# A change to a kernel

A Trainium2 kernel in Tile for eight cores. Each change is traced through the code before it is run; then its result is given, and at the end why.

## The inputs

From the reference program:

~~~python
D_MODEL = 1024
BATCH = 1
SEQ = 256
DEPTH = 2
N_A_LAYERS = max(1, DEPTH // 2)
N_B_LAYERS = DEPTH - N_A_LAYERS
D_RNN = D_MODEL
N_RG_BLOCKS = 8
RG_BW = D_RNN // N_RG_BLOCKS
CONV_WIDTH = 4
RG_C = 8.0
N_HEADS = 8
HEAD_DIM = 128
D_ATTN = N_HEADS * HEAD_DIM
MOBA_BLOCK = 256
MOBA_TOPK = 3
Q_CHUNK = 64
ROPE_THETA = 10000.0
EPS = 1e-6
NEG_INF = -1e30
kernel_name = "hawk_moba_yoco_hybrid"
_drawn_inputs = setup_float32
def setup_float32(seed: int = 0) -> dict:
    key = jax.random.key(0)
    ks = jax.random.split(key, 24)
    f32 = jnp.float32
    nA, nB = N_A_LAYERS, N_B_LAYERS
    def nrm(k, shape, scale):
        return jax.random.normal(k, shape, f32) * scale
    x = jax.random.normal(ks[0], (BATCH, SEQ, D_MODEL), f32)
    a_norm = 1.0 + nrm(ks[1], (nA, D_MODEL), 0.02)
    a_in_w = nrm(ks[2], (nA, D_MODEL, 2 * D_RNN), D_MODEL ** -0.5)
    a_conv_w = nrm(ks[3], (nA, CONV_WIDTH, D_RNN), CONV_WIDTH ** -0.5)
    a_conv_b = nrm(ks[4], (nA, D_RNN), 0.02)
    a_r_w = nrm(ks[5], (nA, N_RG_BLOCKS, RG_BW, RG_BW), RG_BW ** -0.5)
    a_r_b = nrm(ks[6], (nA, D_RNN), 0.02)
    a_i_w = nrm(ks[7], (nA, N_RG_BLOCKS, RG_BW, RG_BW), RG_BW ** -0.5)
    a_i_b = nrm(ks[8], (nA, D_RNN), 0.02)
    a_c = jax.random.uniform(ks[9], (nA, D_RNN), f32, 0.9, 0.999)
    a_base = a_c ** (1.0 / RG_C)
    a_lambda = jnp.log(a_base) - jnp.log1p(-a_base)
    a_out_w = nrm(ks[10], (nA, D_RNN, D_MODEL), D_RNN ** -0.5)
    kv_norm = 1.0 + nrm(ks[11], (D_MODEL,), 0.02)
    kv_w = nrm(ks[12], (D_MODEL, 2 * D_ATTN), D_MODEL ** -0.5)
    k_norm = 1.0 + nrm(ks[13], (HEAD_DIM,), 0.02)
    b_norm = 1.0 + nrm(ks[14], (nB, D_MODEL), 0.02)
    b_in_w = nrm(ks[15], (nB, D_MODEL, 2 * D_ATTN), D_MODEL ** -0.5)
    q_norm = 1.0 + nrm(ks[16], (nB, HEAD_DIM), 0.02)
    b_out_w = nrm(ks[17], (nB, D_ATTN, D_MODEL), D_ATTN ** -0.5)
    return {"x": x, "a_norm": a_norm, "a_in_w": a_in_w, "a_conv_w": a_conv_w, "a_conv_b": a_conv_b,
            "a_r_w": a_r_w, "a_r_b": a_r_b, "a_i_w": a_i_w, "a_i_b": a_i_b, "a_lambda": a_lambda,
            "a_out_w": a_out_w, "kv_norm": kv_norm, "kv_w": kv_w, "k_norm": k_norm,
            "b_norm": b_norm, "b_in_w": b_in_w, "q_norm": q_norm, "b_out_w": b_out_w}
def setup_float32(seed=0):
    import zlib
    import numpy as np
    out = dict(_drawn_inputs(seed))
    spreads = {}
    factors = {'a_norm': 6.02,
     'a_r_b': 8.0,
     'a_i_b': 8.0,
     'kv_norm': 8.0,
     'k_norm': 8.0,
     'b_norm': 8.0,
     'q_norm': 8.0}
    for name, (base, spread) in spreads.items():
        noise = np.random.default_rng([zlib.crc32(name.encode()), seed]).standard_normal(out[name].shape)
        drawn = base * np.exp(spread * noise) if base else spread * noise
        out[name] = __import__('jax').numpy.asarray(drawn.astype(out[name].dtype))
    for name, factor in factors.items():
        out[name] = (out[name] * factor).astype(out[name].dtype)
    return out
def setup_inputs():
    return {k: jnp.asarray(v).astype(jnp.bfloat16) for k, v in setup_float32(0).items()}
~~~

## The kernel

This version passes the check below. Lines that stand in the diff are not repeated here, as marked.

~~~python
import math
import numpy as np
import concourse.bass as bass
from concourse import mybir
BF = mybir.dt.bfloat16
HF = mybir.dt.float16
F32 = mybir.dt.float32
AF = mybir.ActivationFunctionType
ALU = mybir.AluOpType
P = 128
EPS = 1e-6
NEG = -1e30
RG_C = 8.0
SYNC = mybir.DependencyInfo(mybir.DependencyClass.Sync, mybir.DependencyReason.DATA)
def input_shard_spec():
    c = ("core_a", "core_b", "hbm")
    return {
        "a_conv_w": (None, None, c),
        "a_conv_b": (None, c),
        "a_r_w": (None, c, None, None),
        "a_r_b": (None, c),
        "a_i_w": (None, c, None, None),
        "a_i_b": (None, c),
        "a_lambda": (None, c),
        "a_out_w": (None, None, c),
        "b_out_w": (None, None, c),
    }
def rope_table():
    half = 64
    inv = 10000.0 ** (-np.arange(half, dtype=np.float32) / np.float32(half))
    ang = inv[:, None].astype(np.float32) * np.arange(256, dtype=np.float32)[None, :]
    ang = np.concatenate([ang, ang], axis=0)
    return np.stack([np.cos(ang), np.sin(ang)], axis=1).astype(np.float32)
def kernel(tc, ins, outs):
# ... lines 35 to 126 stand in the diff
    x2g = [st([P, 8, P], HF, f"x2g{t}") for t in range(2)]
    og = [st([P, P], HF, f"og{t}") for t in range(2)]
    ogg = [st([P, 8, P], HF, f"ogg{t}") for t in range(2)]
# ... lines 130 to 135 stand in the diff
        def gather(i, dst, src):
            inc = cc.remote_dma_broadcast_einops(
# ... lines 138 to 219 stand in the diff
        ti = st([P, 256], F32, "ti")
        tg = st([P, 2, P], F32, "tg")
# ... lines 222 to 230 stand in the diff
        V.tensor_tensor(w[:], a[:], a[:], ALU.mult)
        V.scalar_tensor_tensor(w[:], w[:], 1.0, tl[:], ALU.add, ALU.mult)
        for t in range(2):
            tt = slice(t * P, (t + 1) * P)
            S.activation(w[:, tt], w[:, tt], AF.Sqrt, scale=1.0 / 16)
        S.preload_act_table_set("natural_log_exp_and_others")
# ... lines 237 to 249 stand in the diff
            V.tensor_tensor_scan(
                hs[:, tt], a[:, tt], bt[:, tt],
                0.0 if t == 0 else hs[:, t * P - 1 : t * P], ALU.mult, ALU.add,
# ... lines 253 to 376 stand in the diff
                out[0, t * P : (t + 1) * P, :], obg[t][:].rearrange("p k n -> p (k n)")
            )
~~~

## The check

Each version is built for the chip and then run in the instruction-level simulator with its race detector on. The run must end, and the outputs must be finite and agree with the reference within bounds. A version can fail by a data race, a semaphore race, a deadlock, NaN or inf, wrong values, a read of memory that it has not written, or a refusal by the build. The simulator fills memory that was never written with NaN and refuses most reads of bytes that still belong to an earlier tile. Tile gives a tile its slot at its first write; tiles of one tag take their slots in the order in which the code first writes them, while other ready work may be reordered; a deadlock over slots is found when the kernel is built.

## Change 1, to the kernel above

~~~diff
--- before.py
+++ after.py
@@ -35,92 +35,17 @@
     nc = tc.nc
     tab_d = nc.inline_tensor(rope_table(), name="rope_tab")
     with tc.tile_pool(name="sb", bufs=1) as sb, tc.tile_pool(
-        name="ps", bufs=7, space=bass.MemoryType.PSUM
-    ) as pp, tc.tile_pool(name="psw", bufs=1, space=bass.MemoryType.PSUM) as pw:
+        name="ps", bufs=1, space=bass.MemoryType.PSUM
+    ) as pp:
         with tc.manual_schedule():
-            body(tc, nc, ins, outs[0], tab_d, sb, pp, pw)
-def body(tc, nc, ins, out, tab_d, sb, pp, pw):
-    def ps(shape, dt=F32):
-        return pp.tile(shape, dt, name="ps", tag="ps")
+            body(tc, nc, ins, outs[0], tab_d, sb, pp)
+def body(tc, nc, ins, out, tab_d, sb, pp):
+    def ps(bank, shape, dt=F32):
+        return pp.tile(shape, dt, name="ps_" + bank, tag=bank)
     def st(shape, dt, name):
         return sb.tile(shape, dt, name=name)
     V, S, G, PE, SY = nc.vector, nc.scalar, nc.gpsimd, nc.tensor, nc.sync
     x = ins["x"]
-    xt = [st([P, 1024], BF, f"x{t}") for t in range(2)]
-    wA = st([P, 2, 8, P], BF, "wA")
-    prmA = st([8, P], BF, "prmA")
-    prmB = st([8, P], BF, "prmB")
-    prmC = st([18, P], BF, "prmC")
-    rw = st([P, 2, P], BF, "rw")
-    SY.dma_start(xt[0][:], x[0, 0:P, :])
-    S.dma_start(prmA[:], ins["a_norm"][0].rearrange("(k p) -> k p", p=P))
-    SY.dma_start(xt[1][:], x[0, P : 2 * P, :])
-    SY.dma_start(prmB[0:4], ins["a_conv_w"][0])
-    acol = S.partition_id() * P
-    wa_src = ins["a_in_w"][0].rearrange("(k p) n -> p k n", p=P)
-    S.dma_start(wA[:, 0], wa_src[:, :, bass.ds(acol, P)])
-    SY.dma_start(rw[:, 0], ins["a_r_w"][0, 0])
-    SY.dma_start(rw[:, 1], ins["a_i_w"][0, 0])
-    for row, nm in ((4, "a_lambda"), (5, "a_r_b"), (6, "a_i_b"), (7, "a_conv_b")):
-        SY.dma_start(prmB[row : row + 1], ins[nm][:, :])
-    S.dma_start(wA[:, 1], wa_src[:, :, bass.ds(acol + 1024, P)])
-    S.preload_act_table_set("softplus")
-    col = SY.partition_id() * P
-    xc = st([P, 2, P], BF, "xc")
-    SY.dma_start(prmC[0:8], ins["kv_norm"].rearrange("(k p) -> k p", p=P))
-    SY.dma_start(prmC[8:16], ins["b_norm"][0].rearrange("(k p) -> k p", p=P))
-    SY.dma_start(prmC[16:17], ins["k_norm"][:].unsqueeze(0))
-    SY.dma_start(prmC[17:18], ins["q_norm"][:, :])
-    SY.dma_start(xc[:], x[0].rearrange("(t p) d -> p t d", p=P)[:, :, bass.ds(col, P)])
-    wAo = st([P, 8, P], BF, "wAo")
-    SY.dma_start(wAo[:], ins["a_out_w"][0].rearrange("(k p) n -> p k n", p=P))
-    W4r = st([P, 4, 8, P], BF, "W4r")
-    W4 = st([P, 4, 8, P], HF, "W4")
-    kv_src = ins["kv_w"].rearrange("(k p) n -> p k n", p=P)
-    b_src = ins["b_in_w"][0].rearrange("(k p) n -> p k n", p=P)
-    tab = st([P, 2, 256], F32, "tab")
-    SY.dma_start(W4r[:, 0], kv_src[:, :, bass.ds(col, P)])
-    SY.dma_start(tab[:], tab_d[:, :, :])
-    SY.dma_start(W4r[:, 1], b_src[:, :, bass.ds(col, P)])
-    ident = st([P, P], BF, "ident")
-    mask = st([P, P], BF, "mask")
-    rot = st([P, P], BF, "rot")
-    idh = st([P, P], HF, "idh")
-    ones = st([P, P], BF, "ones")
-    onef = st([P, 1], F32, "onef")
-    epsb = st([P, 1], F32, "epsb")
-    mhalf = st([P, 2], F32, "mhalf")
-    xbn = st([P, 4 + 256], HF, "xbn")
-    wrm = st([P, 512], BF, "wrm")
-    V.memset(ones[:], 1.0)
-    V.memset(wrm[:], 0.0)
-    V.memset(onef[:], 1.0)
-    V.memset(epsb[:], EPS)
-    V.memset(mhalf[:], -0.5)
-    V.memset(xbn[:, 0:4], 0.0)
-    G.memset(ident[:], 0.0)
-    G.affine_select(
-        ident[:], ident[:], pattern=[[-1, P]], base=0, channel_multiplier=1,
-        compare_op=ALU.not_equal, fill=1.0,
-    )
-    G.memset(mask[:], 0.0)
-    G.affine_select(
-        mask[:], mask[:], pattern=[[-1, P]], base=0, channel_multiplier=1,
-        compare_op=ALU.is_ge, fill=NEG,
-    )
-    G.memset(rot[:], 0.0)
-    G.affine_select(
-        rot[:], rot[:], pattern=[[-1, P]], base=-64, channel_multiplier=1,
-        compare_op=ALU.not_equal, fill=-1.0,
-    )
-    G.affine_select(
-        rot[:], rot[:], pattern=[[-1, P]], base=64, channel_multiplier=1,
-        compare_op=ALU.not_equal, fill=1.0,
-    )
-    wps = pw.tile([P, 512], F32, name="wps")
-    def warm(n, w=512):
-        for _ in range(n):
-            PE.matmul(wps[:, 0:w], ones[:], wrm[:, 0:w], start=True, stop=True)
     y = [st([P, P], HF, f"y{t}") for t in range(2)]
     yg = [st([P, 8, P], HF, f"yg{t}") for t in range(2)]
     x2b = [st([P, P], HF, f"x2b{t}") for t in range(2)]
@@ -130,6 +55,30 @@
     ob = [st([P, P], BF, f"ob{t}") for t in range(2)]
     obg = [st([P, 8, P], BF, f"obg{t}") for t in range(2)]
     bufs = yg + x2g + ogg + obg
+    xt = [st([P, 1024], BF, f"x{t}") for t in range(2)]
+    wA = st([P, 2, 8, P], BF, "wA")
+    prmA = st([8, P], BF, "prmA")
+    prmB = st([8, P], BF, "prmB")
+    prmC = st([18, P], BF, "prmC")
+    rw = st([P, 2, P], BF, "rw")
+    xc = st([P, 2, P], BF, "xc")
+    wAo = st([P, 8, P], BF, "wAo")
+    wBo = st([P, 8, P], BF, "wBo")
+    W4r = st([P, 4, 8, P], BF, "W4r")
+    W4 = st([P, 4, 8, P], HF, "W4")
+    tab = st([P, 2, 256], F32, "tab")
+    wa_src = ins["a_in_w"][0].rearrange("(k p) n -> p k n", p=P)
+    kv_src = ins["kv_w"].rearrange("(k p) n -> p k n", p=P)
+    b_src = ins["b_in_w"][0].rearrange("(k p) n -> p k n", p=P)
+    ident = st([P, P], BF, "ident")
+    mask = st([P, P], BF, "mask")
+    rot = st([P, P], BF, "rot")
+    idh = st([P, P], HF, "idh")
+    ones = st([P, P], BF, "ones")
+    onef = st([P, 1], F32, "onef")
+    epsb = st([P, 1], F32, "epsb")
+    xbn = st([P, 4 + 256], HF, "xbn")
+    wrm = st([P, 512], BF, "wrm")
     with tc.collective(
         replica_groups=[list(range(8))], shared_outs=[b[:] for b in bufs], sems=8
     ) as cc:
@@ -138,82 +87,138 @@
                 dst[:], src[:], remote_sem=cc.sems[i], repeat="R p f -> S p R f"
             )
             cc.wait_inc(cc.sems[i], inc, acquire=[dst[:]])
-            return cc.last_trigger
+        SY.dma_start(xt[0][:], x[0, 0:P, :])
+        S.preload_act_table_set("softplus")
+        S.dma_start(prmA[:], ins["a_norm"][0].rearrange("(k p) -> k p", p=P))
+        SY.dma_start(xt[1][:], x[0, P : 2 * P, :])
+        SY.dma_start(prmB[0:4], ins["a_conv_w"][0])
+        acol = S.partition_id() * P
+        S.dma_start(wA[:, 0], wa_src[:, :, bass.ds(acol, P)])
+        SY.dma_start(rw[:, 0], ins["a_r_w"][0, 0])
+        SY.dma_start(rw[:, 1], ins["a_i_w"][0, 0])
+        S.dma_start(wA[:, 1], wa_src[:, :, bass.ds(acol + 1024, P)])
+        col = SY.partition_id() * P
+        SY.dma_start(wAo[:], ins["a_out_w"][0].rearrange("(k p) n -> p k n", p=P))
+        SY.dma_start(W4r[:, 0], kv_src[:, :, bass.ds(col, P)])
+        SY.dma_start(W4r[:, 1], b_src[:, :, bass.ds(col, P)])
+        SY.dma_start(xc[:], x[0].rearrange("(t p) d -> p t d", p=P)[:, :, bass.ds(col, P)])
+        SY.dma_start(tab[:], tab_d[:, :, :])
+        SY.dma_start(W4r[:, 2, 0:4], b_src[:, 0:4, bass.ds(col + 1024, P)])
+        V.memset(ones[:], 1.0)
+        V.memset(wrm[:], 0.0)
+        V.memset(onef[:], 1.0)
+        V.memset(epsb[:], EPS)
+        V.memset(xbn[:, 0:4], 0.0)
+        G.memset(ident[:], 0.0)
+        G.affine_select(
+            ident[:], ident[:], pattern=[[-1, P]], base=0, channel_multiplier=1,
+            compare_op=ALU.not_equal, fill=1.0,
+        )
+        for row, nm in ((4, "a_lambda"), (5, "a_r_b"), (6, "a_i_b"), (7, "a_conv_b")):
+            G.dma_start(prmB[row : row + 1], ins[nm][:, :])
+        wps = ps("h", [P, 512])
+        def warm(n, w=512):
+            for _ in range(n):
+                PE.matmul(wps[:, 0:w], ones[:], wrm[:, 0:w], start=True, stop=True)
         warm(5)
         V.tensor_copy(idh[:], ident[:])
-        anp = ps([P, 8], BF)
-        PE.transpose(anp[:], prmA[:], ident[0:8, 0:8])
         an = st([P, 8], BF, "an")
-        V.tensor_copy(an[:], anp[:])
+        anf = st([P, 8], F32, "anf")
         xT = [st([P, 8, P], HF, f"xT{t}") for t in range(2)]
         ss = st([P, 2], F32, "ss")
         rs = st([P, 2], F32, "rs")
         dg = st([P, 2, P], HF, "dg")
-        rbc = st([P, 2, P], F32, "rbc")
-        rbc_ps = ps([P, 2, P])
         junk = st([P, 1024], BF, "junk")
-        for t in range(2):
-            xp = ps([P, 8, P], BF)
-            for k in range(8):
-                PE.transpose(xp[:, k], xt[t][:, k * P : (k + 1) * P], ident[:])
-            for h in range(2):
-                ks = slice(4 * h, 4 * h + 4)
-                V.tensor_tensor(
-                    xT[t][:, ks], xp[:, ks], an[:, ks].unsqueeze(2).to_broadcast([P, 4, P]), ALU.mult
-                )
+        xp = [[ps("bcde"[2 * t + h], [P, 4, P], BF) for h in range(2)] for t in range(2)]
+        for k in range(8):
+            PE.transpose(xp[0][k // 4][:, k % 4], xt[0][:, k * P : (k + 1) * P], ident[:])
+            if k == 1:
+                anp = ps("a", [P, 8], BF)
+                PE.transpose(anp[:], prmA[:], ident[0:8, 0:8])
+        for k in range(8):
+            PE.transpose(xp[1][k // 4][:, k % 4], xt[1][:, k * P : (k + 1) * P], ident[:])
+        warm(2, 256)
+        def evac(t, h):
+            ks = slice(4 * h, 4 * h + 4)
+            V.tensor_tensor(
+                xT[t][:, ks], xp[t][h][:], an[:, ks].unsqueeze(2).to_broadcast([P, 4, P]), ALU.mult
+            )
+        def rstd(t):
+            tt = slice(t, t + 1)
+            G.tensor_scalar(rs[:, tt], ss[:, tt], 1024 * EPS, -0.5, ALU.add, ALU.pow)
+        V.tensor_copy(an[:], anp[:])
+        V.tensor_copy(anf[:], anp[:])
+        evac(0, 0)
+        evac(0, 1)
+        for t in range(2):
             S.activation(junk[:], xt[t][:], AF.Square, accum_out=ss[:, t : t + 1])
-        for t in range(2):
-            tt = slice(t, t + 1)
-            V.tensor_scalar(ss[:, tt], ss[:, tt], 1.0 / 1024, EPS, ALU.mult, ALU.add)
-            G.tensor_tensor(rs[:, tt], ss[:, tt], mhalf[:, tt], ALU.pow)
-        prB = ps([P, 8], BF)
-        PE.transpose(prB[:], prmB[:], ident[0:8, 0:8])
+            rstd(t)
+        evac(1, 0)
+        V.tensor_scalar(dg[:, 0], ident[:], rs[:, 0:1], 32.0, ALU.mult, ALU.mult)
+        V.tensor_tensor(
+            xT[1][:, 4:6], xp[1][1][:, 0:2], an[:, 4:6].unsqueeze(2).to_broadcast([P, 2, P]), ALU.mult
+        )
+        for k in (6, 7):
+            S.activation(xT[1][:, k], xp[1][1][:, k - 4], AF.Copy, scale=anf[:, k : k + 1])
+        prB = ps("a", [P, 8], BF)
         prb = st([P, 8], F32, "prb")
         prh = st([P, 8], BF, "prh")
-        xb_ps = ps([P, 2, P])
-        for t in range(2):
-            for k in range(8):
-                PE.matmul(xb_ps[:, t], wA[:, 0, k], xT[t][:, k], start=k == 0, stop=k == 7)
-        for t in range(2):
-            V.tensor_scalar(dg[:, t], ident[:], rs[:, t : t + 1], None, ALU.mult)
-            PE.matmul(rbc_ps[:, t], ones[:], dg[:, t], start=True, stop=True)
+        rbc_ps = ps("f", [P, 2, P])
+        xb_ps = ps("g", [P, 2, P])
+        for k in range(8):
+            PE.matmul(xb_ps[:, 0], wA[:, 0, k], xT[0][:, k], start=k == 0, stop=k == 7)
+        PE.transpose(prB[:], prmB[:], ident[0:8, 0:8])
+        PE.matmul(rbc_ps[:, 0], ones[:], dg[:, 0], start=True, stop=True)
+        for k in range(8):
+            PE.matmul(xb_ps[:, 1], wA[:, 0, k], xT[1][:, k], start=k == 0, stop=k == 7)
+        V.tensor_copy(prh[:], prB[:])
+        V.tensor_scalar(dg[:, 1], ident[:], rs[:, 1:2], 32.0, ALU.mult, ALU.mult)
+        PE.matmul(rbc_ps[:, 1], ones[:], dg[:, 1], start=True, stop=True)
         V.tensor_copy(prb[:], prB[:])
-        V.tensor_copy(prh[:], prB[:])
+        rwk = st([P, 3, 4, P], HF, "rwk")
+        for k in range(4):
+            V.tensor_scalar(rwk[:, 0, k], rw[:, 0], prb[:, k : k + 1], None, ALU.mult)
+        rbc = st([P, 2, P], F32, "rbc")
+        sp = st([P, 1], F32, "sp")
         S.copy(rbc[:], rbc_ps[:])
-        sp = st([P, 1], F32, "sp")
         S.activation(sp[:], prb[:, 4:5], AF.Softplus, scale=-1.0)
         S.preload_act_table_set("exp_and_others")
-        rwk = st([P, 3, 4, P], HF, "rwk")
-        cwb = prh[:, 0:4].unsqueeze(2).to_broadcast([P, 4, P])
-        V.tensor_tensor(rwk[:, 0], rw[:, 0].unsqueeze(1).to_broadcast([P, 4, P]), cwb, ALU.mult)
         V.tensor_tensor(
             xbn[:, 4:260].rearrange("p (t f) -> p t f", t=2), xb_ps[:], rbc[:], ALU.mult
         )
-        ri_ps = ps([P, 2, 256])
-        cv_ps = ps([P, 256])
-        gb_ps = ps([P, 2])
-        for k in range(4):
-            PE.matmul(ri_ps[:, 0], rwk[:, 0, k], xbn[:, 1 + k : 257 + k], start=k == 0, stop=k == 3)
+        for k in range(4):
+            G.tensor_scalar(rwk[:, 2, k], ident[:], prb[:, k : k + 1], None, ALU.mult)
+        ri_ps = ps("b", [P, 2, 256])
+        gb_ps = ps("a", [P, 2])
         for g in range(2):
             PE.matmul(gb_ps[:, g : g + 1], rw[:, g], prh[:, 7:8], start=True, stop=True)
+        for k in range(4):
+            PE.matmul(ri_ps[:, 0], rwk[:, 0, k], xbn[:, 1 + k : 257 + k], start=k == 0, stop=k == 3)
         gb = st([P, 2], F32, "gb")
-        nsp4 = st([P, 2], F32, "nsp4")
+        sp4 = st([P, 1], F32, "sp4")
         V.tensor_tensor(gb[:], gb_ps[:], prb[:, 5:7], ALU.add)
         V.tensor_scalar(gb[:], gb[:], 0.5, None, ALU.mult)
-        V.tensor_scalar(nsp4[:, 0:1], sp[:], -RG_C / 2, None, ALU.mult)
-        V.tensor_scalar(nsp4[:, 1:2], sp[:], RG_C / 2, None, ALU.mult)
-        V.tensor_tensor(rwk[:, 1], rw[:, 1].unsqueeze(1).to_broadcast([P, 4, P]), cwb, ALU.mult)
-        V.tensor_tensor(rwk[:, 2], ident[:].unsqueeze(1).to_broadcast([P, 4, P]), cwb, ALU.mult)
-        for k in range(4):
-            PE.matmul(ri_ps[:, 1], rwk[:, 1, k], xbn[:, 1 + k : 257 + k], start=k == 0, stop=k == 3)
-        g_ps = ps([P, 2, P])
+        V.tensor_scalar(sp4[:], sp[:], RG_C / 2, None, ALU.mult)
+        for k in range(4):
+            V.tensor_scalar(rwk[:, 1, k], rw[:, 1], prb[:, k : k + 1], None, ALU.mult)
+        ii_ps = ps("c", [P, 256])
+        for k in range(4):
+            PE.matmul(ii_ps[:], rwk[:, 1, k], xbn[:, 1 + k : 257 + k], start=k == 0, stop=k == 3)
+        g_ps = ps("d", [P, 2, P])
+        cv_ps = ps("e", [P, 256])
         for t in range(2):
             for k in range(8):
                 PE.matmul(g_ps[:, t], wA[:, 1, k], xT[t][:, k], start=k == 0, stop=k == 7)
         for k in range(4):
             PE.matmul(cv_ps[:], rwk[:, 2, k], xbn[:, 1 + k : 257 + k], start=k == 0, stop=k == 3)
+        for row, nm in ((0, "kv_norm"), (8, "b_norm")):
+            src = ins[nm][:] if nm == "kv_norm" else ins[nm][0]
+            G.dma_start(prmC[row : row + 8], src.rearrange("(k p) -> k p", p=P))
+        G.dma_start(prmC[16:17], ins["k_norm"][:].unsqueeze(0))
+        G.dma_start(prmC[17:18], ins["q_norm"][:, :])
         gn = st([P, 2, P], F32, "gn")
         tr = st([P, 256], F32, "tr")
+        u = st([P, 256], F32, "u")
         a = st([P, 256], F32, "a")
         tl = st([P, 256], F32, "tl")
         w = st([P, 256], F32, "w")
@@ -222,9 +227,10 @@
         bt = st([P, 256], F32, "bt")
         hs = st([P, 256], F32, "hs")
         S.activation(tr[:], ri_ps[:, 0], AF.Tanh, bias=gb[:, 0:1], scale=0.5)
-        S.activation(a[:], tr[:], AF.Exp, bias=nsp4[:, 0:1], scale=nsp4[:, 0:1])
-        S.activation(tl[:], tr[:], AF.Tanh, bias=nsp4[:, 1:2], scale=nsp4[:, 1:2])
-        S.activation(ti[:], ri_ps[:, 1], AF.Tanh, bias=gb[:, 1:2], scale=0.5)
+        V.tensor_scalar(u[:], tr[:], 1.0, sp4[:], ALU.add, ALU.mult)
+        S.activation(ti[:], ii_ps[:], AF.Tanh, bias=gb[:, 1:2], scale=0.5)
+        S.activation(a[:], u[:], AF.Exp, scale=-1.0)
+        S.activation(tl[:], u[:], AF.Tanh)
         V.tensor_tensor(gn[:], g_ps[:], rbc[:], ALU.mult)
         S.activation(tg[:], gn[:], AF.Tanh, scale=0.5)
         S.preload_act_table_set("sqrt_and_others")
@@ -237,13 +243,16 @@
         V.tensor_scalar(bt[:], cv_ps[:], prb[:, 7:8], None, ALU.add)
         V.scalar_tensor_tensor(bt[:], ti[:], 1.0, bt[:], ALU.add, ALU.mult)
         V.scalar_tensor_tensor(gn[:], tg[:], 1.0, gn[:], ALU.add, ALU.mult)
-        prC = ps([P, 18], BF)
+        warm(12)
+        prC = ps("a", [P, 18], BF)
         PE.transpose(prC[:], prmC[:], ident[0:18, 0:18])
-        prc = st([P, 18], BF, "prc")
-        prf = st([P, 2], F32, "prf")
+        prc = st([P, 18], F32, "prc")
         V.tensor_copy(prc[:], prC[:])
-        V.tensor_copy(prf[:, 0:1], prC[:, 16:17])
-        V.tensor_scalar(prf[:, 1:2], prC[:, 17:18], 1.0 / math.sqrt(P), None, ALU.mult)
+        V.tensor_scalar(prc[:, 17:18], prc[:, 17:18], 1.0 / math.sqrt(P), None, ALU.mult)
+        x2p = [ps("eg"[t], [P, P]) for t in range(2)]
+        for t in range(2):
+            PE.matmul(x2p[t][:], xc[:, t], ident[:], start=True, stop=False)
+        warm(6)
         for t in range(2):
             tt = slice(t * P, (t + 1) * P)
             V.tensor_tensor(bt[:, tt], bt[:, tt], w[:, tt], ALU.mult)
@@ -253,124 +262,219 @@
             )
             yi = V.tensor_tensor(y[t][:], hs[:, tt], gn[:, t], ALU.mult)
             gather(t, yg[t], y[t])
-        d = SY.dma_start(W4r[:, 2], kv_src[:, :, bass.ds(col + 1024, P)])
+        d = SY.dma_start(W4r[:, 2, 4:8], b_src[:, 4:8, bass.ds(col + 1024, P)])
         tc.add_manual_dep(d.ins, yi.ins.name, SYNC, reason="send first")
-        def fold(z, c0):
-            V.tensor_tensor(
-                W4[:, z], W4r[:, z], prc[:, c0 : c0 + 8].unsqueeze(2).to_broadcast([P, 8, P]), ALU.mult
-            )
-        CG = [st([P, 2, P], F32, f"CG{t}") for t in range(2)]
-        SG = [st([P, 2, P], F32, f"SG{t}") for t in range(2)]
-        for t in range(2):
+        G.memset(mask[:], 0.0)
+        G.affine_select(
+            mask[:], mask[:], pattern=[[-1, P]], base=0, channel_multiplier=1,
+            compare_op=ALU.is_ge, fill=NEG,
+        )
+        G.memset(rot[:], 0.0)
+        G.affine_select(
+            rot[:], rot[:], pattern=[[-1, P]], base=-64, channel_multiplier=1,
+            compare_op=ALU.not_equal, fill=-1.0,
+        )
+        G.affine_select(
+            rot[:], rot[:], pattern=[[-1, P]], base=64, channel_multiplier=1,
+            compare_op=ALU.not_equal, fill=1.0,
+        )
+        def foldv(z, k, c0):
+            V.tensor_scalar(W4[:, z, k], W4r[:, z, k], prc[:, c0 + k : c0 + k + 1], None, ALU.mult)
+        def folds(z, k, c0):
+            S.activation(W4[:, z, k], W4r[:, z, k], AF.Copy, scale=prc[:, c0 + k : c0 + k + 1])
+        for k in range(8):
+            foldv(0, k, 0)
+        for k in range(8):
+            folds(1, k, 8)
+        for t in range(2):
+            for k in range(8):
+                PE.matmul(x2p[t][:], wAo[:, k], yg[t][:, k], start=False, stop=k == 7)
+            if t == 0:
+                warm(2)
+            xi = S.copy(x2b[t][:], x2p[t][:])
+            gather(2 + t, x2g[t], x2b[t])
+        for k in range(8):
+            foldv(2, k, 8)
+        d = SY.dma_start(W4r[:, 3], kv_src[:, :, bass.ds(col + 1024, P)])
+        tc.add_manual_dep(d.ins, xi.ins.name, SYNC, reason="send first")
+        SY.dma_start(wBo[:], ins["b_out_w"][0].rearrange("(k p) n -> p k n", p=P))
+        warm(4)
+        def pair(shape, dt, nm):
+            return [st(shape, dt, f"{nm}{t}") for t in range(2)]
+        sq = pair([P, 8, P], HF, "sq")
+        usq = pair([P, 2, P], BF, "usq")
+        t1 = pair([P, 2, P], HF, "t1")
+        t2 = pair([P, 2, P], HF, "t2")
+        mes = pair([P, P], BF, "mes")
+        rr = pair([P, 2, P], F32, "rr")
+        rxb = pair([P, P], F32, "rxb")
+        kqn = pair([P, 2, P], HF, "kqn")
+        ve = pair([P, P], HF, "ve")
+        gx = pair([P, P], F32, "gx")
+        ge = pair([P, P], F32, "ge")
+        gs = pair([P, P], F32, "gs")
+        mx = pair([P, 1], F32, "mx")
+        den = pair([P, 1], F32, "den")
+        rd = pair([P, 1], F32, "rd")
+        rx = pair([P, 1], F32, "rx")
+        pr = pair([P, 2, P], HF, "pr")
+        dp = pair([P, P], HF, "dp")
+        pT = pair([P, 2, P], HF, "pT")
+        kq = [ps("ba"[t], [P, 2, P]) for t in range(2)]
+        ms, un, rp, gv, sc, pp_, op = ([None, None] for _ in range(7))
+        def mm_kq(t, z):
+            for k in range(8):
+                PE.matmul(kq[t][:, z], W4[:, z, k], x2g[t][:, k], start=k == 0, stop=k == 7)
+        def do_sq(t):
+            V.tensor_tensor(sq[t][:], x2g[t][:], x2g[t][:], ALU.mult)
+        def mm_ms(t):
+            ms[t] = ps("ch"[t], [P, P + 1])
+            for k in range(8):
+                PE.matmul(ms[t][:, 0:P], ones[:], sq[t][:, k], start=k == 0, stop=k == 7)
+        def do_mes(t):
+            V.tensor_scalar(mes[t][:], ms[t][:, 0:P], EPS / 1024, EPS * EPS, ALU.mult, ALU.add)
+        def do_usq(t):
+            S.activation(usq[t][:], kq[t][:], AF.Square)
+        def do_t(t, dst, c):
             for z in range(2):
-                for T, c in ((CG, 0), (SG, 1)):
-                    G.tensor_scalar(
-                        T[t][:, z], tab[:, c, t * P : (t + 1) * P], prf[:, z : z + 1], None, ALU.mult
-                    )
-        fold(0, 0)
-        fold(1, 8)
-        for t in range(2):
-            x2p = ps([P, P])
-            PE.matmul(x2p[:], xc[:, t], ident[:], start=True, stop=False)
-            warm(4)
-            for k in range(8):
-                PE.matmul(x2p[:], wAo[:, k], yg[t][:, k], start=False, stop=k == 7)
-            xi = S.copy(x2b[t][:], x2p[:])
-            gather(2 + t, x2g[t], x2b[t])
-        fold(2, 0)
-        d = SY.dma_start(W4r[:, 3], b_src[:, :, bass.ds(col + 1024, P)])
-        tc.add_manual_dep(d.ins, xi.ins.name, SYNC, reason="send first")
-        wBo = st([P, 8, P], BF, "wBo")
-        SY.dma_start(wBo[:], ins["b_out_w"][0].rearrange("(k p) n -> p k n", p=P))
-        warm(5)
-        kqn = [st([P, 2, P], HF, f"kqn{t}") for t in range(2)]
-        ve = [st([P, P], HF, f"ve{t}") for t in range(2)]
-        gs = [st([P, P], F32, f"gs{t}") for t in range(2)]
-        for t in range(2):
-            sq = st([P, 8, P], HF, f"sq{t}")
-            V.tensor_tensor(sq[:], x2g[t][:], x2g[t][:], ALU.mult)
-            kq = ps([P, 2, P])
-            for z in range(2):
-                for k in range(8):
-                    PE.matmul(kq[:, z], W4[:, z, k], x2g[t][:, k], start=k == 0, stop=k == 7)
-            msb = ps([P, P])
-            for k in range(8):
-                PE.matmul(msb[:], ones[:], sq[:, k], start=k == 0, stop=k == 7)
-            usq = st([P, 2, P], BF, f"usq{t}")
-            S.activation(usq[:], kq[:], AF.Square)
-            t1 = st([P, 2, P], HF, f"t1{t}")
-            t2 = st([P, 2, P], HF, f"t2{t}")
-            mes = st([P, P], BF, f"mes{t}")
-            V.tensor_tensor(t1[:], kq[:], CG[t][:], ALU.mult)
-            V.tensor_tensor(t2[:], kq[:], SG[t][:], ALU.mult)
-            V.tensor_scalar(mes[:], msb[:], EPS / 1024, EPS * EPS, ALU.mult, ALU.add)
-            un = ps([P, 2, P])
-            PE.matmul(un[:], ones[:], usq[:], start=True, stop=False)
-            PE.matmul(un[:], ones[:], mes[:].unsqueeze(1).to_broadcast([P, 2, P]), start=False, stop=True)
-            rr = st([P, 2, P], F32, f"rr{t}")
-            S.activation(rr[:], un[:], AF.Ln, scale=1.0 / P)
-            S.activation(rr[:], rr[:], AF.Exp, scale=-0.5)
-            rp = ps([P, 2, P])
-            PE.matmul(rp[:], ident[:], t1[:], start=True, stop=False)
-            PE.matmul(rp[:], rot[:], t2[:], start=False, stop=True)
-            V.tensor_tensor(kqn[t][:], rp[:], rr[:], ALU.mult)
-            if t == 0:
-                fold(3, 8)
-            gv = ps([P, 2, P])
-            rxb = st([P, P], F32, f"rxb{t}")
-            S.activation(rxb[:], msb[:], AF.Ln, scale=1.0 / 1024, bias=epsb[:])
-            S.activation(rxb[:], rxb[:], AF.Exp, scale=-0.5)
-            for k in range(8):
-                PE.matmul(gv[:, 1], x2g[t][:, k], W4[:, 2, k], start=k == 0, stop=k == 7)
+                V.scalar_tensor_tensor(
+                    dst[t][:, z], kq[t][:, z], prc[:, 16 + z : 17 + z],
+                    tab[:, c, t * P : (t + 1) * P], ALU.mult, ALU.mult,
+                )
+        def mm_un(t):
+            un[t] = ps("dc"[t], [P, 2, P])
+            PE.matmul(un[t][:], ones[:], mes[t][:].unsqueeze(1).to_broadcast([P, 2, P]), start=True, stop=False)
+            PE.matmul(un[t][:], ones[:], usq[t][:], start=False, stop=True)
+        def do_rr(t):
+            S.activation(rr[t][:], un[t][:], AF.Ln, scale=1.0 / P)
+            S.activation(rr[t][:], rr[t][:], AF.Exp, scale=-0.5)
+        def do_rx(t):
+            S.activation(rxb[t][:], ms[t][:, 0:P], AF.Ln, scale=1.0 / 1024, bias=epsb[:])
+            S.activation(rxb[t][:], rxb[t][:], AF.Exp, scale=-0.5)
+        def mm_rp(t):
+            rp[t] = ps("e", [P, 2, P])
+            PE.matmul(rp[t][:], ident[:], t1[t][:], start=True, stop=False)
+            PE.matmul(rp[t][:], rot[:], t2[t][:], start=False, stop=True)
+        def do_kqn(t):
+            V.tensor_tensor(kqn[t][:], rp[t][:], rr[t][:], ALU.mult)
+        def mm_rx(t):
+            PE.matmul(ms[t][:, P : P + 1], rxb[t][0:1, :], onef[0:1, :], start=True, stop=True)
+        def mm_g(t):
+            gv[t] = ps("fb"[t], [P, 2, P])
+            for k in range(8):
+                PE.matmul(gv[t][:, 0], W4[:, 2, k], x2g[t][:, k], start=k == 0, stop=k == 7)
+        def mm_v(t):
+            for k in range(8):
+                PE.matmul(gv[t][:, 1], x2g[t][:, k], W4[:, 3, k], start=k == 0, stop=k == 7)
+        def mm_sc(t):
             n = t + 1
-            sc = ps([P, 256])
-            PE.matmul(sc[:, t * P : n * P], ident[:], mask[:], start=True, stop=False)
-            PE.matmul(sc[:, t * P : n * P], kqn[t][:, 1], kqn[t][:, 0], start=False, stop=True)
+            sc[t] = ps("gc"[t], [P, 2, P])
+            PE.matmul(sc[t][:, t], ident[:], mask[:], start=True, stop=False)
+            PE.matmul(sc[t][:, t], kqn[t][:, 1], kqn[t][:, 0], start=False, stop=True)
             if t:
-                PE.matmul(sc[:, 0:P], kqn[t][:, 1], kqn[0][:, 0], start=True, stop=True)
-            rxp = ps([P, 1])
-            PE.matmul(rxp[:], rxb[0:1, :], onef[0:1, :], start=True, stop=True)
-            for k in range(8):
-                PE.matmul(gv[:, 0], W4[:, 3, k], x2g[t][:, k], start=k == 0, stop=k == 7)
-            mx = st([P, 1], F32, f"mx{t}")
-            V.reduce_max(mx[:], sc[:, 0 : n * P], axis=mybir.AxisListType.X, negate=True)
-            pr = st([P, 2, P], HF, f"pr{t}")
-            den = st([P, 1], F32, f"den{t}")
+                PE.matmul(sc[t][:, 0], kqn[t][:, 1], kqn[0][:, 0], start=True, stop=True)
+        def do_mx(t):
+            V.reduce_max(
+                mx[t][:], sc[t][:, 0 : t + 1].rearrange("p j f -> p (j f)"),
+                axis=mybir.AxisListType.X, negate=True,
+            )
+        def do_p(t):
             S.activation(
-                pr[:, 0:n].rearrange("p j f -> p (j f)"), sc[:, 0 : n * P], AF.Exp,
-                bias=mx[:], accum_out=den[:],
-            )
-            rx = st([P, 1], F32, f"rx{t}")
-            V.tensor_copy(rx[:], rxp[:])
-            S.activation(ve[t][:], gv[:, 1], AF.Copy, scale=rx[:])
-            gx = st([P, P], F32, f"gx{t}")
-            ge = st([P, P], F32, f"ge{t}")
-            rd = st([P, 1], F32, f"rd{t}")
-            dp = st([P, P], HF, f"dp{t}")
-            V.reciprocal(rd[:], den[:])
-            V.tensor_scalar(dp[:], idh[:], rd[:], None, ALU.mult)
-            pT_ps = ps([P, 2, P])
-            for j in range(n):
-                PE.matmul(pT_ps[:, j], pr[:, j], dp[:], start=True, stop=True)
-            pT = st([P, 2, P], HF, f"pT{t}")
-            V.tensor_copy(pT[:, 0:n], pT_ps[:, 0:n])
-            V.tensor_tensor(gx[:], gv[:, 0], rxb[:], ALU.mult)
-            G.tensor_scalar(ge[:], gx[:], -80.0, None, ALU.max)
-            S.activation(ge[:], ge[:], AF.Exp, scale=-1.0)
-            S.activation(ge[:], ge[:], AF.Ln, bias=1.0)
-            S.activation(ge[:], ge[:], AF.Exp, scale=-1.0)
-            G.tensor_tensor(gs[t][:], gx[:], ge[:], ALU.mult)
-            op = ps([P, P])
-            for j in range(n):
-                PE.matmul(op[:], ve[j][:], pT[:, j], start=j == 0, stop=j == n - 1)
-            V.tensor_tensor(og[t][:], op[:], gs[t][:], ALU.mult)
+                pr[t][:, 0 : t + 1], sc[t][:, 0 : t + 1], AF.Exp, bias=mx[t][:], accum_out=den[t][:]
+            )
+        def do_dp(t):
+            V.reciprocal(rd[t][:], den[t][:])
+            V.tensor_scalar(dp[t][:], idh[:], rd[t][:], None, ALU.mult)
+        def mm_pT(t):
+            pp_[t] = ps("da"[t], [P, 2, P])
+            for j in range(t + 1):
+                PE.matmul(pp_[t][:, j], pr[t][:, j], dp[t][:], start=True, stop=True)
+        def do_pT(t):
+            V.tensor_copy(pT[t][:, 0 : t + 1], pp_[t][:, 0 : t + 1])
+        def do_gx(t):
+            V.tensor_tensor(gx[t][:], gv[t][:, 0], rxb[t][:], ALU.mult)
+            V.tensor_scalar(ge[t][:], gx[t][:], -80.0, None, ALU.max)
+        def do_ge(t):
+            S.activation(ge[t][:], ge[t][:], AF.Exp, scale=-1.0)
+            S.activation(ge[t][:], ge[t][:], AF.Ln, bias=1.0)
+            S.activation(ge[t][:], ge[t][:], AF.Exp, scale=-1.0)
+        def do_gs(t):
+            V.tensor_tensor(gs[t][:], gx[t][:], ge[t][:], ALU.mult)
+        def do_ve(t):
+            V.tensor_copy(rx[t][:], ms[t][:, P : P + 1])
+            S.activation(ve[t][:], gv[t][:, 1], AF.Copy, scale=rx[t][:])
+        def mm_pv(t):
+            op[t] = ps("ge"[t], [P, P])
+            for j in range(t + 1):
+                PE.matmul(op[t][:], ve[j][:], pT[t][:, j], start=j == 0, stop=j == t)
+        def do_og(t):
+            V.tensor_tensor(og[t][:], op[t][:], gs[t][:], ALU.mult)
             gather(4 + t, ogg[t], og[t])
-        for t in range(2):
-            fp = ps([P, P])
-            PE.matmul(fp[:], x2b[t][:], idh[:], start=True, stop=False)
-            for k in range(8):
-                PE.matmul(fp[:], ogg[t][:, k], wBo[:, k], start=False, stop=k == 7)
-            S.copy(ob[t][:], fp[:])
+        do_sq(0)
+        mm_kq(0, 0)
+        mm_ms(0)
+        mm_kq(0, 1)
+        do_mes(0)
+        do_usq(0)
+        do_t(0, t1, 0)
+        do_t(0, t2, 1)
+        mm_kq(1, 0)
+        mm_un(0)
+        do_rr(0)
+        mm_kq(1, 1)
+        mm_rp(0)
+        do_rx(0)
+        do_sq(1)
+        do_kqn(0)
+        mm_ms(1)
+        do_usq(1)
+        mm_sc(0)
+        mm_g(0)
+        mm_rx(0)
+        do_t(1, t1, 0)
+        do_mx(0)
+        do_p(0)
+        do_mes(1)
+        do_t(1, t2, 1)
+        mm_un(1)
+        do_rr(1)
+        do_dp(0)
+        mm_rp(1)
+        mm_pT(0)
+        do_rx(1)
+        do_gx(0)
+        do_ge(0)
+        do_pT(0)
+        for k in range(8):
+            foldv(3, k, 0)
+        do_kqn(1)
+        mm_v(0)
+        mm_sc(1)
+        do_mx(1)
+        do_p(1)
+        do_gs(0)
+        do_ve(0)
+        mm_g(1)
+        mm_v(1)
+        mm_pv(0)
+        do_og(0)
+        mm_rx(1)
+        do_dp(1)
+        do_gx(1)
+        do_ve(1)
+        do_ge(1)
+        mm_pT(1)
+        do_pT(1)
+        do_gs(1)
+        mm_pv(1)
+        do_og(1)
+        fp = [ps("fb"[t], [P, P]) for t in range(2)]
+        for t in range(2):
+            PE.matmul(fp[t][:], x2b[t][:], idh[:], start=True, stop=False)
+        for t in range(2):
+            for k in range(8):
+                PE.matmul(fp[t][:], ogg[t][:, k], wBo[:, k], start=False, stop=k == 7)
+            S.copy(ob[t][:], fp[t][:])
             gather(6 + t, obg[t], ob[t])
         for t in range(2):
             SY.dma_start(
~~~

### Trace

1. Hunks in order.
- Pools: `ps` goes from one tag with `bufs=7` plus the `psw` pool to eight tags `a` to `h` with `bufs=1`. Each tile takes one 2 KiB bank, so 8 banks as before.
- Loads, constants and `warm` move inside the collective. `mhalf` and `nsp4` go. `wps` takes tag `h`.
- `gather` loses its return value.
- The norm of `x` uses four half tiles on `b`, `c`, `d`, `e`, then `rbc_ps` on `f` and `xb_ps` on `g`. `rs` comes from a GpSimd pow.
- The gates get `ii_ps` on `c`, `g_ps` on `d`, `cv_ps` on `e`, and a new `u`.
- `prc` becomes F32. `x2p` sits on `e` and `g`, with its residual matmul early.
- `W4` index 2 becomes the gate and 3 becomes V. `W4r[:, 2]` is loaded in two halves.
- The attention becomes small functions with tags by `t`, called in a hand-made interleaving. The final `fp` sits on `f` and `b`.

2. Arithmetic of the norm. The old `rs` was (ss/1024 + EPS)^-0.5. The new one is (ss + 1024·EPS)^-0.5, and `dg` multiplies by 32 = sqrt(1024), so the product is the same. `rbc` therefore keeps its value.

3. Gates. The old `a` was exp(-4·sp·tr - 4·sp). Now `u` = (tr + 1)·`sp4` with `sp4` = 4·sp, and `AF.Exp, scale=-1.0` gives the same value; `tl` = tanh(u) matches too. `gb` is written before `tr` is computed. `ti` reads `ii_ps`, whose four taps come from `rwk[:, 1, k]`, written by the loop just above.

4. Weights. Who writes `W4r[:, 2]`? `0:4` is loaded early and `4:8` after the first sends, both from `b_src` at `col + 1024`. It is folded by `foldv(2, k, 8)` with `b_norm`. `W4r[:, 3]` comes from `kv_src` at `col + 1024` and is folded with offset 0, `kv_norm`. `mm_g` uses index 2 and `mm_v` index 3, so the swap is consistent. The rope scalars `prc[:, 16+z]` are `k_norm` for z=0 and the scaled `q_norm` for z=1, as the old `prf` was.

5. Operands. GpSimd touches `rs`, `ss`, `rwk`, `ident`, `prb`, `mask`, `rot`, all in SBUF; the Trainium skill forbids it PSUM (the PSUM page), and no G line names a PSUM tile. Scalar pointers `prb`, `prc`, `anf`, `rs` are F32 columns.

6. `ms[t]` holds P + 1 fp32 columns: `mm_ms` fills 0 to 127 and `mm_rx` fills column 128 with `start=True`. Does that start damage the earlier sums? The group over 0:P has already stopped, and the Trainium skill's PSUM page says that a first matmul clears the written bits of the bank, not the data. Columns 0:P stay readable.

7. With `bufs=1`, each tag needs the last access of one tile to come before the first write of the next. The tags by first write:
- `a`: `anp`, `prB`, `gb_ps`, `prC`, `kq[1]`, `pp_[1]`. `prb` copies `prB` before the `gb_ps` matmuls; `gb` reads before `prC`; `do_t(1, t2, 1)` precedes `mm_pT(1)`. Each handover is in order.
- `b`: `xp[0][0]`, `ri_ps`, `kq[0]`, `gv[1]`, `fp[1]`. `do_t(0, t2, 1)` is well before `mm_g(1)`, and `do_ve(1)` before `fp`.
- `d`: `xp[1][0]`, `g_ps`, `un[0]`, `pp_[0]`. `do_rr(0)` is before `mm_pT(0)`.
- `e`: `xp[1][1]`, `cv_ps`, `x2p[0]`, `rp[0]`, `rp[1]`, `op[1]`. `bt` reads `cv_ps` before `x2p`, and `do_kqn(0)` precedes `mm_rp(1)`.
- `f`: `rbc_ps`, `gv[0]`, `fp[0]`; in order.
- `g`: `xb_ps`, `x2p[1]`, `sc[0]`, `op[0]`; `do_p(0)` precedes `mm_pv(0)`.
- `h`: `wps`, `ms[1]`. The last `warm(4)` is before `mm_ms(1)`.

8. Tag `c`: `xp[0][1]`, `ii_ps`, then `ms[t] = ps("ch"[t], ...)` gives `ms[0]`, then `un[t] = ps("dc"[t], ...)` gives `un[1]`, then `sc[t] = ps("gc"[t], ...)` gives `sc[1]`. Where is the last read of `ms[0]`? Its readers are `do_mes(0)`, `do_rx(0)` and `V.tensor_copy(rx[t][:], ms[t][:, P : P + 1])` in `do_ve(0)`. The call list has, in this order: `mm_rx(0)`, `do_t(1, t1, 0)`, `do_mx(0)`, `do_p(0)`, `do_mes(1)`, `do_t(1, t2, 1)`, `mm_un(1)`, ..., `do_kqn(1)`, `mm_v(0)`, `mm_sc(1)`, `do_mx(1)`, `do_p(1)`, `do_gs(0)`, `do_ve(0)`. So `un[1]` is first written while a read of `ms[0]` is still to come.

9. Does that close into a cycle? The first matmul of `mm_un(1)` needs the only slot of `c`, whose release needs the copy in `do_ve(0)`. On VectorE in written order that copy stands behind `do_kqn(1)`, which reads `rr[1]`, made by `do_rr(1)` from `un[1]`. It also stands behind `do_mx(1)`, which reads `sc[1]`, written on TensorE after `mm_un(1)`. So `un[1]` waits for the copy and the copy waits for `un[1]`.

10. Could reordering break it? The copy's own data need only `mm_rx(0)`, issued earlier, so a scheduler free to hoist it over `do_kqn(1)` could release the slot. The body runs under `with tc.manual_schedule():`, and its call list is an interleaving written by hand, which points to written order being kept. How that context is implemented is not in the printed lines, so this is the remaining doubt.

11. Remaining places. `x2p[0]` and `x2p[1]` hold open groups on `e` and `g` while `warm` writes `h`; separate banks, so no bits are cleared. `gv[0]` completes its gate group before `mm_v(0)` starts in the same bank. `do_sq(1)` waits on `x2g[1]` through the gather's `acquire`. Each gather keeps its own `cc.sems[i]`, i = 0 to 7, against `sems=8`. `kqn[0]` and `ve[0]` are written before the t=1 readers in the call list.

12. Ranking. Values, operands and the other seven tags show no fault. The one found is tag `c`: `un[1]` claims the bank before the last read of `ms[0]`, and in written order the wait cannot end. A deadlock over that slot is expected at the build; if the copy is hoisted instead, nothing else printed stands against a pass.

Verdict before the run: it deadlocks (chance of passing: 19 in 100).

### Result

The version was refused by the build.

~~~text
AssertionError: tensor_scalar on nc.gpsimd: op0=add and op1=pow must each be one of bypass, add, subtract, mult, max, min, is_equal, is_gt, is_ge, is_le, is_lt, the Pool engine's TENSOR_SCALAR op set (neuron-cc: NCC_IXCG966 "Instruction engine check failed (Pool)"; a bit-vector op pair is a Vector-engine-only form there, NCC_IBIR766). not_equal and the bit-vector ops run on nc.vector.tensor_scalar; divide, pow, mod and abs_max on neither engine's tensor_scalar
~~~

## Trying a fix

The message refuses `op1=pow` in a GpSimd `tensor_scalar`; only `rstd` pairs `add` with `pow`, in `G.tensor_scalar(rs[:, tt], ss[:, tt], 1024 * EPS, -0.5, ALU.add, ALU.pow)`. VectorE's `tensor_scalar` takes no pow either. The old kernel used `G.tensor_tensor` against `mhalf`, which the change deleted. A repair needs ss + 1024·EPS in one allowed op, then that elementwise power; the factor 32 in `dg` stays. No other printed `tensor_scalar` uses pow. The refusal came before any slot check, so the deadlock of steps 8 and 9 is untouched: `un[1]` takes tag `c` while `do_ve(0)` has yet to read `ms[0]`. Copying column P into `rx` directly after its matmul in `mm_rx` frees `c` before `mm_un(1)`.

~~~diff
--- before.py
+++ after.py
@@ -78,4 +78,5 @@
     onef = st([P, 1], F32, "onef")
     epsb = st([P, 1], F32, "epsb")
+    mhalf = st([P, 2], F32, "mhalf")
     xbn = st([P, 4 + 256], HF, "xbn")
     wrm = st([P, 512], BF, "wrm")
@@ -109,4 +110,5 @@
         V.memset(onef[:], 1.0)
         V.memset(epsb[:], EPS)
+        V.memset(mhalf[:], -0.5)
         V.memset(xbn[:, 0:4], 0.0)
         G.memset(ident[:], 0.0)
@@ -146,5 +148,6 @@
         def rstd(t):
             tt = slice(t, t + 1)
-            G.tensor_scalar(rs[:, tt], ss[:, tt], 1024 * EPS, -0.5, ALU.add, ALU.pow)
+            G.tensor_scalar(ss[:, tt], ss[:, tt], 1024 * EPS, None, ALU.add)
+            G.tensor_tensor(rs[:, tt], ss[:, tt], mhalf[:, tt], ALU.pow)
         V.tensor_copy(an[:], anp[:])
         V.tensor_copy(anf[:], anp[:])
@@ -360,4 +363,5 @@
         def mm_rx(t):
             PE.matmul(ms[t][:, P : P + 1], rxb[t][0:1, :], onef[0:1, :], start=True, stop=True)
+            V.tensor_copy(rx[t][:], ms[t][:, P : P + 1])
         def mm_g(t):
             gv[t] = ps("fb"[t], [P, 2, P])
@@ -402,5 +406,4 @@
             V.tensor_tensor(gs[t][:], gx[t][:], ge[t][:], ALU.mult)
         def do_ve(t):
-            V.tensor_copy(rx[t][:], ms[t][:, P : P + 1])
             S.activation(ve[t][:], gv[t][:, 1], AF.Copy, scale=rx[t][:])
         def mm_pv(t):
~~~

The `add` is in the listed Pool set, and the elementwise pow is the form that the passing kernel built. `mhalf` costs 32 bytes per partition. With the copy in `mm_rx(0)`, every access of `ms[0]` precedes `mm_un(1)`, and the copy itself needs only work written earlier. The other tags hand over in order. What remains is another refusal hidden behind the first, such as the three-dimensional `do_p` with `accum_out`, or a race among the moved loads; a pass is more likely than not. Chance of passing: 73 in 100.

The patched version passed the check.

The run confirms that `rstd` builds and the outputs agree; the patched version was not run on a chip. For the check, the patch cures the fault. It gives up the fused instruction and brings back `mhalf`; the add could also stand on VectorE, as before the change. The paragraph before the patch gives "the deadlock of steps 8 and 9" as a fact, but no run showed it. The repair of `rstd` and the move of the copy were never tested apart, so whether the move was needed is not known.

## Why change 1 failed

The deciding rule comes from the message: each engine accepts its own set of ops per instruction form, so an op legal in GpSimd's `tensor_tensor` need not be legal in its `tensor_scalar`. Before the change the exponent tile kept the power in the accepted form. The first call, `rstd(0)`, is enough to raise the error.

On a chip. The build refuses this version, so no program exists and nothing reaches a chip.

The trace in hindsight. Step 5 stopped short. What it states is true, but it checked the GpSimd operands for memory only ("no G line names a PSUM tile") and never tested the ops, although step 1 had recorded "`rs` comes from a GpSimd pow". Step 2 proved the arithmetic of that very line and did not ask whether the instruction is legal. The removed lines showed the risk: the passing code spent an exponent tile on this power, and the change moved `ALU.pow` into an instruction form that the passing code never used it with. The exact op set is not printed before the message.

Steps 8 to 10 named a second possible fault, on tag `c`. The count is right: in the call list `mm_un(1)` precedes `do_ve(0)`, which holds the last read of `ms[0]`. In the patched version that read stands in `mm_rx(0)`, before `mm_un(1)`. Whether the failing version would also deadlock was not tested, since the refusal came first.

Step 12's claim that operands and the rest show no fault, so that nothing else printed stands against a pass, is false: the `rstd` line is printed and the build refuses it. The verdict was right that the version fails and wrong about how: it named a deadlock, and the version was refused for an op.

To carry over. When a change moves an op to another instruction form or another engine, as here by fusing two elementwise instructions into one `tensor_scalar`, check each op against what that engine accepts for that form. An op that the old code used in `tensor_tensor`, here `ALU.pow`, is not thereby allowed as a `tensor_scalar` op.
